# A change to a kernel

A Trainium2 kernel in Tile. Each change is traced through the code before it is run; then its result is given, and at the end why.

## The inputs

From the reference program:

~~~python
D_MODEL = 1024
BATCH = 1
SEQ = 256
DEPTH = 2
NORM_EPS = 1e-6
D_FF = 2816
CONV_CH = 1024
CONV_WIDTH = 31
SSM_D_INNER = 1024
SSM_HEAD_DIM = 64
SSM_HEADS = SSM_D_INNER // SSM_HEAD_DIM
SSM_GROUPS = 2
SSM_STATE = 128
SSM_CONV_WIDTH = 4
SSM_CHUNK = 128
SSM_XBC = SSM_D_INNER + 2 * SSM_GROUPS * SSM_STATE
HYB_IN_COLS = 2 * CONV_CH + SSM_D_INNER + SSM_XBC + SSM_HEADS
HYB_MIX_WIDTH = CONV_CH + SSM_D_INNER
ATTN_HEAD_DIM = 64
ATTN_HEADS = 8
DILATED_PATTERNS = ((128, 1), (512, 4), (2048, 16))
ATTN_GROUPS = len(DILATED_PATTERNS)
ATTN_BLOCK = 128
ATTN_QKV_COLS = 3 * ATTN_GROUPS * ATTN_HEADS * ATTN_HEAD_DIM
ATTN_OUT_WIDTH = ATTN_HEADS * ATTN_HEAD_DIM
N_EVEN = (DEPTH + 1) // 2
N_ODD = DEPTH // 2
kernel_name = 'hybrid_conv_ssd_dilated_attn_macaron'
_drawn_inputs = setup_inputs
def setup_inputs(seed: int = 0) -> dict:
    key = jax.random.key(seed)
    ks = jax.random.split(key, 20)
    def normal(k, shape, scale):
        return jax.random.normal(k, shape, jnp.float32) * scale
    x = normal(ks[0], (BATCH, SEQ, D_MODEL), 1.0)
    norm_g = 1.0 + normal(ks[1], (DEPTH, 6, D_MODEL), 0.05)
    ffn_w1 = normal(ks[2], (DEPTH, 2, D_MODEL, 2 * D_FF), D_MODEL ** -0.5)
    ffn_w2 = normal(ks[3], (DEPTH, 2, D_FF, D_MODEL), D_FF ** -0.5)
    hyb_w_in = normal(ks[4], (N_EVEN, D_MODEL, HYB_IN_COLS), D_MODEL ** -0.5)
    conv_dw_w = normal(ks[5], (N_EVEN, CONV_WIDTH, CONV_CH), CONV_WIDTH ** -0.5)
    conv_dw_b = normal(ks[6], (N_EVEN, CONV_CH), 0.02)
    conv_ln_g = 1.0 + normal(ks[7], (N_EVEN, CONV_CH), 0.05)
    conv_ln_b = normal(ks[8], (N_EVEN, CONV_CH), 0.02)
    ssm_conv_w = normal(ks[9], (N_EVEN, SSM_CONV_WIDTH, SSM_XBC), SSM_CONV_WIDTH ** -0.5)
    ssm_conv_b = normal(ks[10], (N_EVEN, SSM_XBC), 0.02)
    dt0 = jnp.exp(jax.random.uniform(ks[11], (N_EVEN, SSM_HEADS), jnp.float32, math.log(1e-3), math.log(1e-1)))
    ssm_dt_bias = dt0 + jnp.log(-jnp.expm1(-dt0))
    ssm_a_log = jnp.log(jax.random.uniform(ks[12], (N_EVEN, SSM_HEADS), jnp.float32, 1.0, 16.0))
    ssm_d = 1.0 + normal(ks[13], (N_EVEN, SSM_HEADS), 0.1)
    ssm_norm_g = 1.0 + normal(ks[14], (N_EVEN, SSM_D_INNER), 0.05)
    hyb_w_out = normal(ks[15], (N_EVEN, HYB_MIX_WIDTH, D_MODEL), HYB_MIX_WIDTH ** -0.5)
    attn_w_qkv = normal(ks[16], (N_ODD, D_MODEL, ATTN_QKV_COLS), D_MODEL ** -0.5)
    attn_w_o = normal(ks[17], (N_ODD, ATTN_OUT_WIDTH, D_MODEL), ATTN_OUT_WIDTH ** -0.5)
    return {'x': x, 'norm_g': norm_g, 'ffn_w1': ffn_w1, 'ffn_w2': ffn_w2, 'hyb_w_in': hyb_w_in, 'conv_dw_w': conv_dw_w, 'conv_dw_b': conv_dw_b, 'conv_ln_g': conv_ln_g, 'conv_ln_b': conv_ln_b, 'ssm_conv_w': ssm_conv_w, 'ssm_conv_b': ssm_conv_b, 'ssm_dt_bias': ssm_dt_bias, 'ssm_a_log': ssm_a_log, 'ssm_d': ssm_d, 'ssm_norm_g': ssm_norm_g, 'hyb_w_out': hyb_w_out, 'attn_w_qkv': attn_w_qkv, 'attn_w_o': attn_w_o}
def setup_inputs(seed=0):
    import zlib
    import numpy as np
    out = dict(_drawn_inputs(seed))
    spreads = {}
    factors = {'conv_ln_b': 5.765, 'ssm_conv_b': 2.676}
    for name, (base, spread) in spreads.items():
        noise = np.random.default_rng([zlib.crc32(name.encode()), seed]).standard_normal(out[name].shape)
        drawn = base * np.exp(spread * noise) if base else spread * noise
        out[name] = jnp.asarray(drawn.astype(out[name].dtype))
    for name, factor in factors.items():
        out[name] = (out[name] * factor).astype(out[name].dtype)
    return out
~~~

## The kernel

This version passes the check below. Parts that the changes do not touch are left out, as marked.

~~~python
from contextlib import ExitStack
import numpy as np
import concourse.bass as bass
import concourse.tile as tile
from concourse import mybir
from concourse._compat import with_exitstack
F32 = mybir.dt.float32
F32R = mybir.dt.float32r
BF16 = mybir.dt.bfloat16
AF = mybir.ActivationFunctionType
ALU = mybir.AluOpType
AX = mybir.AxisListType
PSUM = bass.MemoryType.PSUM
P = 128
D = 1024
DFF = 2816
SEQ = 256
NT = SEQ // P
KB = D // P
EPS = 1e-6
NCHUNK = DFF // 256
NEG = -1e30
DILATIONS = ((128, 1), (512, 4), (2048, 16))
RAW_BUFS = 2
W_BUFS = 6
AHEAD = 4
HURRY = 2000
LATE = 800
PIECE = 1024
GPSIMD_UNITS = range(39, 58)
SB_BUFS = {"s": 10, "v": 4, "cv": 5, "pt": 4, "sg": 2, "x": 8, "y0": 2, "y1": 2}
PS_BUFS = {"a": 4, "w": 2, "t": 1, "c": 1}
def _unit_a(cols512):
    a = cols512.reshape(KB, P, 512).transpose(1, 0, 2)
    return [a[:, 0:4].reshape(P, 2048), a[:, 4:8].reshape(P, 2048)]
def _unit_b(cols256):
    return [cols256.reshape(KB, P, 256).transpose(1, 0, 2).reshape(P, 2048)]
def _unit_k(rows256):
    return [rows256.reshape(2, P, D).transpose(1, 0, 2).reshape(P, 2048)]
def _ffn_units(w1, w2):
    def g(c):
        return w1[:, c * 256 : (c + 1) * 256]
    def u(c):
        return w1[:, DFF + c * 256 : DFF + (c + 1) * 256]
    def o(c):
        return _unit_k(w2[c * 256 : (c + 1) * 256])
# ... lines 47 to 59 left out
    def val(j):
        return w_in[:, j * 256 : (j + 1) * 256]
    def gate(j):
        return w_in[:, D + j * 256 : D + (j + 1) * 256]
# ... lines 64 to 77 left out
    def sec(s, g):
        a = s * 1536 + g * 512
        return w_qkv[:, a : a + 512]
# ... lines 81 to 91 left out
def _weight_units(i):
    w1, w2 = i["ffn_w1"], i["ffn_w2"]
    out = _ffn_units(w1[0, 0], w2[0, 0])
    out += _hyb_units(i["hyb_w_in"][0], i["hyb_w_out"][0])
    out += _ffn_units(w1[0, 1], w2[0, 1])
    out += _ffn_units(w1[1, 0], w2[1, 0])
    out += _attn_units(i["attn_w_qkv"][0], i["attn_w_o"][0])
    out += _ffn_units(w1[1, 1], w2[1, 1])
    return out
def _chan(a):
    k, c = a.shape
    return a.reshape(k, c // P, P).transpose(2, 1, 0).reshape(P, -1)
def _shape_consts():
    p = np.arange(P)
    ident = np.eye(P)
    after = (p[:, None] > p[None, :]) * 1.0
    upto = (p[:, None] <= p[None, :]) * 1.0
    tabs = []
    for window, dil in DILATIONS:
        for t in range(NT):
            q = p[:, None] + t * P
            k = np.arange((t + 1) * P)[None, :]
            ok = (q >= k) & (q - k <= window) & ((q - k) % dil == 0)
            tabs.append(np.where(ok, k - q, NEG))
    return np.concatenate([ident, after, upto] + tabs, axis=1).astype(np.float32)
C_ID, C_AFTER, C_UPTO, C_TAB = 0, P, 2 * P, 3 * P
N_TAB = 3 * 3 * P
N_CONST = C_TAB + N_TAB
H_DW, H_DB, H_LG, H_LB, H_SW, H_SB = 0, 248, 256, 264, 272, 320
N_CHAN = 332
class Kernel:
    def __init__(self, ctx, tc, x, weights, w_dt, gains, chan, heads, dt_bias, consts, out):
# ... lines 124 to 129 left out
        self.units = {}
        self.bg = []
        pool = lambda name, bufs, **kw: ctx.enter_context(tc.tile_pool(name=name, bufs=bufs, **kw))
        self.raw = pool("raw", RAW_BUFS)
        self.wts = pool("wts", W_BUFS)
        self.slots = pool("slots", 1)
        self.psum = pool("psum", 1, space=PSUM)
        self.gpool = pool("gpool", 2)
# ... lines 138 to 140 left out
        self.h = [self.keep.tile([P, D], F32, name=f"h{t}", tag=f"h{t}") for t in range(NT)]
        for t in range(NT):
            nc.sync.dma_start(out=self.h[t], in_=x[t * P : (t + 1) * P, :])
        cst = self.keep.tile([P, C_TAB], F32, name="cst", tag="cst")
        nc.sync.dma_start(out=cst, in_=consts[:, 0:C_TAB])
        self.cst, self.consts = cst, consts
        self.ident = cst[:, C_ID : C_ID + P]
        self.mhalf = self.keep.tile([P, 1], F32, name="mhalf", tag="mhalf")
        nc.gpsimd.memset(self.mhalf, -0.5)
        self.chan = self.keep.tile([P, N_CHAN], F32, name="chan", tag="chan")
        self.heads = self.keep.tile([P, 2, 16], F32, name="heads", tag="heads")
        self.dt_bias = self.keep.tile([16, 1], F32, name="dtb", tag="dtb")
        self.in_small = (chan, heads, dt_bias, w_dt)
    def nm(self, s):
        self.n += 1
        return f"{s}_{self.n}"
    def slot(self, shape, dt=F32, tag="s"):
        return self.slots.tile(shape, dt, name=self.nm(tag), tag=tag, bufs=SB_BUFS[tag])
    def sm(self, cols, tag=""):
        return self.small.tile([P, cols], F32, name=self.nm("m"), tag=f"m{cols}{tag}", bufs=4 if tag else 12)
    def ps(self, shape, tag="w"):
        return self.psum.tile(shape, F32, name=self.nm("p" + tag), tag=tag, bufs=PS_BUFS[tag])
    def acc_tile(self):
        return [self.ps([P, 512], "a") for _ in range(2)]
    def gain(self, i):
        g = self.gpool.tile([P, D], F32, name=self.nm("g"), tag="g")
        self.nc.sync.dma_start(out=g, in_=self.gains[i : i + 1, :].partition_broadcast(P).rearrange("p a d -> p (a d)"))
        return g
    def split(self, hi, lo, src):
        self.nc.scalar.activation(hi, src, AF.Copy)
        self.nc.vector.tensor_tensor(out=lo, in0=src, in1=hi.bitcast(F32), op=ALU.subtract)
    def prefetch(self, upto):
        while self.next_unit < min(upto, self.weights.shape[0]):
            i = self.next_unit
            raw = self.raw.tile([P, 2048], F32, name=self.nm("raw"), tag="raw")
            self.nc.sync.dma_start(out=raw, in_=self.weights[i])
            hi = self.wts.tile([P, 2048], F32R, name=self.nm("wh"), tag="wh")
            lo = self.wts.tile([P, 2048], F32R, name=self.nm("wl"), tag="wl")
# ... lines 179 to 186 left out
            self.next_unit += 1
    def unit(self, inner):
        i = self.use_unit
        self.use_unit += 1
        self.prefetch(i + 1 + AHEAD)
        hi, lo = self.units.pop(i)
        r = lambda a: a.rearrange("p (k n) -> p k n", n=inner)
        return r(hi), r(lo)
    def mm3(self, out, a, b, start, stop):
        mm = self.nc.tensor.matmul
        mm(out, a[0], b[0], start=start, stop=False)
        mm(out, a[0], b[1], start=False, stop=False)
        mm(out, a[1], b[0], start=False, stop=stop)
    def transposed_tile(self):
        pair = lambda: [self.slot([P, NT, 2, P], F32R, "x") for _ in range(KB // 2)]
        return pair(), pair()
    def xa(self, xT, t, kb):
        return tuple(part[kb // 2][:, t, kb % 2, :] for part in xT)
    def xb(self, xT, kb):
        return tuple(part[kb // 2][:, :, kb % 2, :] for part in xT)
    def tok_major(self, ps_half, xT, t, units):
        for kb in range(KB):
            hi, lo = units[kb // 4]
            k = kb % 4
            self.mm3(ps_half, self.xa(xT, t, kb), (hi[:, k, :], lo[:, k, :]), kb == 0, kb == KB - 1)
    def feat_major(self, ps, xT, unit, blk):
        o = ps.rearrange("p (t n) -> p t n", t=NT)
        hi, lo = unit
        for kb in range(KB):
            w = tuple(a[:, kb, blk * P : (blk + 1) * P] for a in (hi, lo))
            x = self.xb(xT, kb)
            mm = self.nc.tensor.matmul
            mm(o, w[0], x[0], start=kb == 0, stop=False)
            mm(o, w[0], x[1], start=False, stop=False)
            mm(o, w[1], x[0], start=False, stop=kb == KB - 1)
    def acc_pairs(self, acc, lhs, unit, kk, start, stop):
        hi, lo = unit
        for hf in range(2):
            c = slice(hf * 512, (hf + 1) * 512)
            self.mm3(acc[hf], lhs, (hi[:, kk, c], lo[:, kk, c]), start, stop)
    def to_transposed(self, src, hi_of, lo_of, n, banks="tc"):
        nc = self.nc
        for q in range(n // 4):
            ps = self.ps([P, 4, P], banks[q])
            for k in range(4):
                nc.tensor.transpose(ps[:, k, :], src[q][:, k * P : (k + 1) * P], self.ident)
            for j in range(2):
                nc.scalar.activation(hi_of(2 * q + j), ps[:, 2 * j : 2 * j + 2, :], AF.Copy)
            for j in range(2):
                nc.vector.tensor_tensor(out=lo_of(2 * q + j), in0=ps[:, 2 * j : 2 * j + 2, :], in1=hi_of(2 * q + j).bitcast(F32), op=ALU.subtract)
    def rstd(self, sums, eps, tag=""):
        nc = self.nc
        v = self.sm(1, tag)
        nc.vector.tensor_scalar(v, sums[:, 0:1], sums[:, 1:2], eps, ALU.add, ALU.add)
        r = self.sm(1, tag)
        nc.gpsimd.tensor_tensor(out=r, in0=v, in1=self.mhalf, op=ALU.pow)
        return r
    def sumsq(self, acc, src, scale):
        junk = self.gpool.tile([P, 512], BF16, name=self.nm("j"), tag="junk")
        self.nc.scalar.activation(junk, src, AF.Square, scale=scale, accum_out=acc)
    def post_pre(self, t, y, half, gpost, gpre, xT, last=False):
        with self.tc.high_priority(offset=HURRY):
            self._post_pre(t, y, half, gpost, gpre, xT, last)
    def _post_pre(self, t, y, half, gpost, gpre, xT, last):
        nc = self.nc
        f = 2.0 if half else 1.0
        h = self.h[t]
        hs = [slice(hf * 512, (hf + 1) * 512) for hf in range(2)]
        yg = [self.slot([P, 512], tag=f"y{t}") for _ in range(2)]
        if y is not None:
            ss = self.sm(2, t)
            for hf in range(2):
                self.sumsq(ss[:, hf : hf + 1], y[hf], f / 32.0)
                if hf == 1:
                    r = self.rstd(ss, f * f * EPS, t)
                nc.vector.tensor_tensor(out=yg[hf], in0=y[hf], in1=gpost[:, hs[hf]], op=ALU.mult)
        s2 = self.sm(2, t) if gpre is not None else None
        for hf in range(2):
            if y is not None:
                nc.vector.scalar_tensor_tensor(out=h[:, hs[hf]], in0=yg[hf], scalar=r, in1=h[:, hs[hf]], op0=ALU.mult, op1=ALU.add)
            if last:
                nc.sync.dma_start(out=self.out[t * P : (t + 1) * P, hs[hf]], in_=h[:, hs[hf]])
            if gpre is not None:
                self.sumsq(s2[:, hf : hf + 1], h[:, hs[hf]], 1 / 32.0)
                nc.vector.tensor_tensor(out=yg[hf], in0=h[:, hs[hf]], in1=gpre[:, hs[hf]], op=ALU.mult)
        if gpre is None:
            return
        r2 = self.rstd(s2, EPS, t)
        for hf in range(2):
            nc.vector.tensor_scalar(yg[hf], yg[hf], r2, None, ALU.mult)
        self.to_transposed(yg, lambda j: xT[0][j][:, t], lambda j: xT[1][j][:, t], KB)
    def gated_tok(self, xT, func, consume):
        nc = self.nc
        units = [[self.unit(512), self.unit(512)] for _ in range(2)]
        prods = []
        for t in range(NT):
            row = []
            for c in range(2):
                ps = self.ps([P, 512])
                self.tok_major(ps, xT, t, units[c])
                row.append(self.gate_mul(ps, func))
            prods.append(row)
        for c in range(2):
            pt = self.ps([P, NT, 2, P], "t")
            for t in range(NT):
                for b in range(2):
                    nc.tensor.transpose(pt[:, t, b, :], prods[t][c][:, b * P : (b + 1) * P], self.ident)
            consume(c, pt.rearrange("p t b n -> p b t n"))
    def gate_mul(self, ps, func, out=None):
        if out is None:
            out = self.slot([P, 256], tag="pt")
        sg = self.slot([P, 256], tag="sg")
        self.nc.scalar.activation(sg, ps[:, 0:256], func)
        self.nc.vector.tensor_tensor(out=out, in0=sg, in1=ps[:, 256:512], op=ALU.mult)
        return out
    def gated_feat(self, xT, func):
        first, second = self.unit(256), self.unit(256)
        out = self.slot([P, 2, SEQ], tag="cv")
        for b in range(2):
            ps = self.ps([P, 512])
            self.feat_major(ps[:, 0:256], xT, first, b)
            self.feat_major(ps[:, 256:512], xT, second, b)
            self.gate_mul(ps, func, out[:, b, :])
        return out
    def ffn(self, xT, done):
        nc = self.nc
        hid = {}
        def hid_tile(c):
            hid[c] = tuple(self.slot([P, NT, 2, P], F32R) for _ in range(2))
            return tuple(a.rearrange("p t b n -> p b t n") for a in hid[c])
        def consume(c, src):
            hi, lo = hid_tile(c)
            nc.scalar.activation(hi, src, AF.Copy)
            nc.vector.tensor_tensor(out=lo, in0=src, in1=hi.bitcast(F32), op=ALU.subtract)
        self.gated_tok(xT, AF.Silu, consume)
        acc = [None, None]
        def down(c, t, unit):
            if acc[t] is None:
                acc[t] = self.acc_tile()
            for b in range(2):
                self.acc_pairs(acc[t], (hid[c][0][:, t, b, :], hid[c][1][:, t, b, :]), unit, b, c == 0 and b == 0, c == NCHUNK - 1 and b == 1)
        for c in range(2, NCHUNK):
            pr = self.gated_feat(xT, AF.Silu)
            hi, lo = hid_tile(c)
            self.split(hi, lo, pr.rearrange("p b (t n) -> p b t n", t=NT))
            ready = [0, 1] if c == 2 else [c - 1] if c <= NCHUNK - 3 else []
            for d in ready:
                unit = self.unit(D)
                for t in range(NT):
                    down(d, t, unit)
        tail = [(c, self.unit(D)) for c in range(NCHUNK - 3, NCHUNK)]
        for t in range(NT):
            for c, unit in tail:
                down(c, t, unit)
            done(t, acc[t])
    def hybrid(self, xT, done):
        nc = self.nc
        chan = self.chan
        src_chan, src_heads, src_dtb, src_wdt = self.in_small
        glu = []
        def consume(c, src):
            g = self.slot([P, 2, SEQ], tag="cv")
            nc.scalar.activation(g.rearrange("p b (t n) -> p b t n", t=NT), src, AF.Copy)
            glu.append(g)
        self.gated_tok(xT, AF.Sigmoid, consume)
        for c in (2, 3):
            glu.append(self.gated_feat(xT, AF.Sigmoid))
        def long_conv():
            out = []
            for j in range(4):
                acc = self.ps([P, 2, SEQ], "c")
                for b in range(2):
                    ct = 2 * j + b
                    w = chan[:, H_DW + ct * 31 : H_DW + ct * 31 + 31]
                    nc.scalar.activation(acc[:, b, :], glu[j][:, b, :], AF.Identity, bias=chan[:, H_DB + ct : H_DB + ct + 1], scale=w[:, 30:31])
                for s in range(1, 31):
                    for b in range(2):
                        w = chan[:, H_DW + (2 * j + b) * 31 + 30 - s :][:, 0:1]
                        nc.vector.scalar_tensor_tensor(out=acc[:, b, s:], in0=glu[j][:, b, : SEQ - s], scalar=w, in1=acc[:, b, s:], op0=ALU.mult, op1=ALU.add)
                o = self.slot([P, 2, SEQ], tag="cv")
                nc.scalar.activation(o, acc, AF.Copy)
                out += [o[:, 0, :], o[:, 1, :]]
            return out
        def xbc_pair(j):
            unit = self.unit(256)
            o = self.slot([P, 2, SEQ])
            for b in range(2):
                ct = 2 * j + b
                src = self.ps([P, SEQ])
                self.feat_major(src, xT, unit, b)
                w = lambda tap: chan[:, H_SW + ct * 4 + tap : H_SW + ct * 4 + tap + 1]
                nc.scalar.activation(o[:, b, :], src, AF.Identity, bias=chan[:, H_SB + ct : H_SB + ct + 1], scale=w(3))
                for s in range(1, 4):
                    nc.vector.scalar_tensor_tensor(out=o[:, b, s:], in0=src[:, : SEQ - s], scalar=w(3 - s), in1=o[:, b, s:], op0=ALU.mult, op1=ALU.add)
            r = self.slot([P, 2, SEQ])
            nc.scalar.activation(r, o, AF.Silu)
            return r
        bT = xbc_pair(4)
        cT = xbc_pair(5)
        pd, pt = self.ps([P, SEQ]), self.ps([P, NT * 16])
        o = pd[0:16, 0:SEQ].rearrange("p (t n) -> p t n", t=NT)
        for kb in range(KB):
            xh, xl = self.xb(xT, kb)
            wh, wl = (a[:, kb, :] for a in self.wdt)
            nc.tensor.matmul(o, wh, xh, start=kb == 0, stop=False)
            nc.tensor.matmul(o, wh, xl, start=False, stop=False)
            nc.tensor.matmul(o, wl, xh, start=False, stop=kb == KB - 1)
        dtr = self.slot([16, SEQ])
        nc.vector.tensor_scalar(dtr, pd[0:16, 0:SEQ], self.dt_bias[:, 0:1], None, ALU.add)
        for t in range(NT):
            nc.tensor.transpose(pt[:, 16 * t : 16 * t + 16], dtr[:, t * P : (t + 1) * P], self.ident[0:16, 0:16])
        N = NT * 16
        xr = self.sm(N)
        nc.vector.tensor_copy(out=xr, in_=pt)
        V = nc.vector
        ab, e, q, p, dt, a = (self.sm(N) for _ in range(6))
        V.scalar_tensor_tensor(out=ab, in0=xr, scalar=-1.0, in1=xr, op0=ALU.mult, op1=ALU.max)
        nc.scalar.activation(e, ab, AF.Exp, scale=-1.0)
        ea = self.sm(16)
        nc.scalar.activation(ea, self.heads[:, 0, :], AF.Exp)
        V.tensor_scalar(ab, e, 2.0, None, ALU.add)
        V.reciprocal(out=ab, in_=ab)
        V.tensor_tensor(out=e, in0=e, in1=ab, op=ALU.mult)
        V.tensor_tensor(out=q, in0=e, in1=e, op=ALU.mult)
        V.tensor_scalar(p, q, 1.0 / 15, None, ALU.mult)
        for k in (13, 11, 9, 7, 5, 3):
            V.scalar_tensor_tensor(out=p, in0=p, scalar=1.0 / k, in1=q, op0=ALU.add, op1=ALU.mult)
        V.scalar_tensor_tensor(out=p, in0=p, scalar=1.0, in1=e, op0=ALU.add, op1=ALU.mult)
        V.tensor_scalar(xr, xr, 0.0, None, ALU.max)
        V.scalar_tensor_tensor(out=dt, in0=p, scalar=2.0, in1=xr, op0=ALU.mult, op1=ALU.add)
        V.tensor_tensor(out=a.rearrange("p (t h) -> p t h", t=NT), in0=dt.rearrange("p (t h) -> p t h", t=NT), in1=ea.unsqueeze(1).to_broadcast([P, NT, 16]), op=ALU.mult)
        after = self.cst[:, C_AFTER : C_AFTER + P]
        upto = self.cst[:, C_UPTO : C_UPTO + P]
        cb = self.slot([P, NT, 2, P])
        for t in range(NT):
            pc = self.ps([P, 2, P])
            for g in range(2):
                nc.tensor.matmul(pc[:, g, :], bT[:, g, t * P : (t + 1) * P], cT[:, g, t * P : (t + 1) * P], start=True, stop=True)
            V.tensor_tensor(out=cb[:, t], in0=pc, in1=upto.unsqueeze(1).to_broadcast([P, 2, P]), op=ALU.mult)
        pb, pg = self.ps([P, 2, P]), self.ps([P, 16])
        for g in range(2):
            nc.tensor.transpose(pb[:, g, :], bT[:, g, 0:P], self.ident)
        nc.tensor.matmul(pg, upto, a[:, 16:32], start=True, stop=True)
        b0 = self.slot([P, 2, P], tag="pt")
        V.tensor_copy(out=b0, in_=pb)
        grow = self.sm(16)
        nc.scalar.activation(grow, pg, AF.Exp, scale=-1.0)
        scale0 = self.sm(16)
        def decays(t, g):
            out = []
            for k in (2 * g, 2 * g + 1):
                am = self.slot([P, 4, P])
                nc.gpsimd.tensor_tensor(
                    out=am,
                    in0=a[:, t * 16 + 4 * k : t * 16 + 4 * k + 4].unsqueeze(2).to_broadcast([P, 4, P]),
                    in1=upto.unsqueeze(1).to_broadcast([P, 4, P]),
                    op=ALU.mult,
                )
                pz = self.ps([P, 4, P])
                nc.tensor.matmul(pz.rearrange("p h n -> p (h n)"), after, am.rearrange("p h n -> p (h n)"), start=True, stop=True)
                dec = self.slot([P, 4, P])
                nc.scalar.activation(dec, pz, AF.Exp, scale=-1.0)
                if t == 0:
                    V.tensor_tensor(out=scale0[:, 4 * k : 4 * k + 4], in0=dec[:, :, P - 1], in1=dt[:, 4 * k : 4 * k + 4], op=ALU.mult)
                for j in range(4):
                    hd = 4 * k + j
                    V.scalar_tensor_tensor(out=dec[:, j, :], in0=dec[:, j, :], scalar=dt[:, t * 16 + hd : t * 16 + hd + 1], in1=cb[:, t, g, :], op0=ALU.mult, op1=ALU.mult)
                out.append(dec)
            return out
        xs = [[None, None] for _ in range(NT)]
        for half in range(2):
            px = [self.ps([P, 512], "a") for _ in range(NT)]
            for j in (2 * half, 2 * half + 1):
                xc = xbc_pair(j)
                for b in range(2):
                    for t in range(NT):
                        c = (j % 2) * 2 + b
                        nc.tensor.transpose(px[t][:, c * P : (c + 1) * P], xc[:, b, t * P : (t + 1) * P], self.ident)
            for t in range(NT):
                xs[t][half] = self.slot([P, 512], tag="v")
                nc.scalar.activation(xs[t][half], px[t], AF.Copy)
        def by_head(vec, n=8):
            return vec.unsqueeze(2).to_broadcast([P, n, 64])
        def heads_view(ap):
            return ap.rearrange("p (h c) -> p h c", c=64)
        zu = [[self.unit(512), self.unit(512)] for _ in range(2)]
        zs = []
        for t in range(NT):
            row = []
            for c in range(2):
                ps = self.ps([P, 512])
                self.tok_major(ps, xT, t, zu[c])
                z = self.slot([P, 512], tag=f"y{t}")
                nc.scalar.activation(z, ps, AF.Silu)
                row.append(z)
            zs.append(row)
        gy = self.gain(12)
        ybT = [[self.slot([P, NT, 2, P], F32R, "x") for _ in range(4)] for _ in range(2)]
        st = [None, None]
        for t in range(NT):
            ss = self.sm(2)
            for g in range(2):
                hs = slice(8 * g, 8 * g + 8)
                lt = decays(t, g)
                y = xs[t][g]
                py = self.ps([P, 512], "a")
                for hh in range(8):
                    nc.tensor.matmul(py[:, hh * 64 : (hh + 1) * 64], lt[hh // 4][:, hh % 4, :], y[:, hh * 64 : (hh + 1) * 64], start=True, stop=True)
                if t == 0:
                    xk = self.slot([P, 512])
                    V.tensor_tensor(out=heads_view(xk), in0=heads_view(y), in1=by_head(scale0[:, hs]), op=ALU.mult)
                    pst = self.ps([P, 512])
                    nc.tensor.matmul(pst, b0[:, g, :], xk, start=True, stop=True)
                    st[g] = self.slot([P, 512])
                    nc.scalar.activation(st[g], pst, AF.Copy)
                nc.gpsimd.tensor_tensor(out=heads_view(y), in0=heads_view(y), in1=by_head(self.heads[:, 1, hs]), op=ALU.mult)
                V.tensor_tensor(out=y, in0=y, in1=py, op=ALU.add)
                if t == 1:
                    po = self.ps([P, 512])
                    nc.tensor.matmul(po, cT[:, g, P : 2 * P], st[g], start=True, stop=True)
                    yo = self.slot([P, 512])
                    V.tensor_tensor(out=heads_view(yo), in0=heads_view(po), in1=by_head(grow[:, hs]), op=ALU.mult)
                    V.tensor_tensor(out=y, in0=y, in1=yo, op=ALU.add)
                V.tensor_tensor(out=y, in0=y, in1=zs[t][g], op=ALU.mult)
                self.sumsq(ss[:, g : g + 1], y, 1 / 32.0)
            r = self.rstd(ss, EPS)
            for g in range(2):
                V.scalar_tensor_tensor(out=xs[t][g], in0=xs[t][g], scalar=r, in1=gy[:, g * 512 : (g + 1) * 512], op0=ALU.mult, op1=ALU.mult)
            self.to_transposed(xs[t], lambda j: ybT[0][j][:, t], lambda j: ybT[1][j][:, t], KB, "tt")
        acc = [None] * NT
        def out_unit(src, j, t, unit, start, stop):
            for b in range(2):
                self.acc_pairs(acc[t], self.xa(src, t, 2 * j + b), unit, b, start and b == 0, stop and b == 1)
        for t in range(NT):
            acc[t] = self.acc_tile()
        for j in range(4):
            unit = self.unit(D)
            for t in range(NT):
                out_unit(ybT, j, t, unit, j == 0, False)
        hid = long_conv()
        cn = []
        for t in range(NT):
            s1 = self.sm(2)
            c = [self.slot([P, 512], tag="v") for _ in range(2)]
            for g in range(2):
                pl = self.ps([P, 512])
                for b in range(4):
                    nc.tensor.transpose(pl[:, b * P : (b + 1) * P], hid[4 * g + b][:, t * P : (t + 1) * P], self.ident)
                nc.scalar.activation(c[g], pl, AF.Identity, accum_out=s1[:, g : g + 1])
            nm = self.sm(1)
            V.tensor_scalar(nm, s1[:, 0:1], s1[:, 1:2], -1.0 / D, ALU.add, ALU.mult)
            s2 = self.sm(2)
            for g in range(2):
                V.tensor_scalar(c[g], c[g], nm, None, ALU.add)
                self.sumsq(s2[:, g : g + 1], c[g], 1 / 32.0)
            r = self.rstd(s2, EPS)
            for g in range(2):
                V.tensor_scalar(c[g], c[g], r, None, ALU.mult)
            cn.append(c)
        yaT = [[self.slot([P, NT, 2, P], F32R) for _ in range(4)] for _ in range(2)]
        for t in range(NT):
            for q in range(2):
                pl = self.ps([P, 4, P], "t")
                for k in range(4):
                    nc.tensor.transpose(pl[:, k, :], cn[t][q][:, k * P : (k + 1) * P], self.ident)
                for j in range(2):
                    sl = self.slot([P, 2, P], tag="pt")
                    for b in range(2):
                        k = 4 * q + 2 * j + b
                        nc.scalar.activation(sl[:, b, :], pl[:, 2 * j + b, :], AF.Silu, bias=chan[:, H_LB + k : H_LB + k + 1], scale=chan[:, H_LG + k : H_LG + k + 1])
                    self.split(yaT[0][2 * q + j][:, t], yaT[1][2 * q + j][:, t], sl)
        unit = self.unit(D)
        for t in range(NT):
            out_unit(yaT, 0, t, unit, False, False)
        tail = [(j, self.unit(D)) for j in (1, 2, 3)]
        for t in range(NT):
            for j, unit in tail:
                out_unit(yaT, j, t, unit, False, j == 3)
            done(t, acc[t])
    def load_small(self):
        nc = self.nc
        chan, heads, dtb, wdt = self.in_small
        nc.sync.dma_start(out=self.chan, in_=chan)
        nc.sync.dma_start(out=self.heads, in_=heads.partition_broadcast(P))
        nc.sync.dma_start(out=self.dt_bias, in_=dtb)
        raw = self.keep.tile([P, KB, 16], F32, name="wdt", tag="wdt")
        nc.sync.dma_start(out=raw, in_=wdt)
        self.wdt = tuple(self.keep.tile([P, KB, 16], F32R, name=n, tag=n) for n in ("wdth", "wdtl"))
        self.split(self.wdt[0], self.wdt[1], raw)
    def attention(self, xT, done):
        nc = self.nc
        V = nc.vector
        vs = [None] * 3
        def values(groups):
            units = [[self.unit(512), self.unit(512)] for _ in groups]
            for t in range(NT):
                for i, g in enumerate(groups):
                    ps = self.ps([P, 512])
                    self.tok_major(ps, xT, t, units[i])
                    v = self.slot([P, 512], tag="v")
                    nc.scalar.activation(v, ps, AF.Copy)
                    vs[g] = (vs[g] or []) + [v]
        def proj(scale):
            tiles = []
            for _ in range(2):
                unit = self.unit(256)
                o = self.slot([P, 2, SEQ], tag="cv")
                for b in range(2):
                    ps = self.ps([P, SEQ])
                    self.feat_major(ps, xT, unit, b)
                    nc.scalar.activation(o[:, b, :], ps, AF.Copy, scale=scale)
                tiles.append(o)
            return tiles
        top = [None] * NT
        den = [None] * NT
        num = [None] * NT
        def softmax(g, qT, kT):
# ... lines 604 to 606 left out
            for t in range(NT):
                nk = (t + 1) * P
                per = 4 // (t + 1)
                tab = tabs[:, t * P : t * P + nk]
                mx = self.sm(8)
                tiles = {}
                mxv = mx.rearrange("p (b r) -> p b r", r=2)
                for i in range(4 // per):
                    ps = [self.ps([P, per, nk], "a") for _ in range(2)]
                    for j in range(per):
                        b = i * per + j
                        for r in range(2):
                            rows = slice(r * 64, r * 64 + 64)
                            q = qT[b // 2][rows, b % 2, t * P : (t + 1) * P]
                            k = kT[b // 2][rows, b % 2, 0:nk]
                            nc.tensor.matmul(ps[r][:, j, :], q, k, start=True, stop=True)
                    for r in range(2):
                        s = self.slot([P, per, nk])
                        for j in range(per):
                            hd = 2 * (i * per + j) + r
                            V.scalar_tensor_tensor(out=s[:, j, :], in0=tab, scalar=2.0 ** -(hd + 1), in1=ps[r][:, j, :], op0=ALU.mult, op1=ALU.add)
                            tiles[hd] = s[:, j, :]
                        V.tensor_reduce(out=mxv[:, i * per : (i + 1) * per, r], in_=s, axis=AX.X, op=ALU.max)
# ... lines 630 to 695 left out
        units = [self.unit(D) for _ in range(2)]
# ... lines 697 to 702 left out
    def run(self):
# ... lines 704 to 711 left out
        xT = self.transposed_tile()
# ... lines 713 to 717 left out
        for i, (stage, half) in enumerate(stages):
            box = {}
            def done(t, y):
                last = i == len(stages) - 1
                if t == 0:
                    box["post"] = self.gain(2 * i + 1)
                    box["pre"] = None if last else self.gain(2 * i + 2)
                    box["x"] = None if last else self.transposed_tile()
                self.post_pre(t, y, half, box["post"], box["pre"], box["x"], last=last)
            stage(xT, done)
            xT = box["x"]
@with_exitstack
def tile_hybrid_blocks(ctx: ExitStack, tc: tile.TileContext, *args):
    Kernel(ctx, tc, *args).run()
def kernel(**inputs):
# ... lines 733 to 735 left out
    units = np.stack(_weight_units(i))
# ... lines 737 to 758 left out
    for name, a in arrays.items():
        feed[f"in_{name}"] = np.ascontiguousarray(a)
        args.append(nc.dram_tensor(f"in_{name}", a.shape, F32, kind="ExternalInput").ap())
    args.append(nc.dram_tensor("out_0", (SEQ, D), F32, kind="ExternalOutput").ap())
# ... lines 763 to 767 left out
~~~

## The check

Each version is built for the chip and then run in the instruction-level simulator with its race detector on. The run must end, and the outputs must be finite and agree with the reference within bounds. A version can fail by a data race, a semaphore race, a deadlock, NaN or inf, wrong values, a read of memory that it has not written, or a refusal by the build. The simulator fills memory that was never written with NaN and refuses most reads of bytes that still belong to an earlier tile. Tile gives a tile its slot at its first write; tiles of one tag take their slots in the order in which the code first writes them, while other ready work may be reordered; a deadlock over slots is found when the kernel is built.

## Change 1, to the kernel above

~~~diff
--- before.py
+++ after.py
@@ -27,7 +27,7 @@
 HURRY = 2000
 LATE = 800
 PIECE = 1024
-GPSIMD_UNITS = range(39, 58)
+GPSIMD_UNITS = range(42, 58)
 SB_BUFS = {"s": 10, "v": 4, "cv": 5, "pt": 4, "sg": 2, "x": 8, "y0": 2, "y1": 2}
 PS_BUFS = {"a": 4, "w": 2, "t": 1, "c": 1}
 def _unit_a(cols512):
@@ -275,22 +275,22 @@
         for hf in range(2):
             nc.vector.tensor_scalar(yg[hf], yg[hf], r2, None, ALU.mult)
         self.to_transposed(yg, lambda j: xT[0][j][:, t], lambda j: xT[1][j][:, t], KB)
-    def gated_tok(self, xT, func, consume):
+    def gated_tok(self, xT, func, consume, bank="t"):
         nc = self.nc
         units = [[self.unit(512), self.unit(512)] for _ in range(2)]
-        prods = []
-        for t in range(NT):
-            row = []
-            for c in range(2):
-                ps = self.ps([P, 512])
-                self.tok_major(ps, xT, t, units[c])
-                row.append(self.gate_mul(ps, func))
-            prods.append(row)
+        prods = {}
+        def product(t, c):
+            ps = self.ps([P, 512])
+            self.tok_major(ps, xT, t, units[c])
+            prods[t, c] = self.gate_mul(ps, func)
+        product(0, 0)
+        product(0, 1)
         for c in range(2):
-            pt = self.ps([P, NT, 2, P], "t")
+            product(1, c)
+            pt = self.ps([P, NT, 2, P], bank)
             for t in range(NT):
                 for b in range(2):
-                    nc.tensor.transpose(pt[:, t, b, :], prods[t][c][:, b * P : (b + 1) * P], self.ident)
+                    nc.tensor.transpose(pt[:, t, b, :], prods[t, c][:, b * P : (b + 1) * P], self.ident)
             consume(c, pt.rearrange("p t b n -> p b t n"))
     def gate_mul(self, ps, func, out=None):
         if out is None:
@@ -339,50 +339,8 @@
             for c, unit in tail:
                 down(c, t, unit)
             done(t, acc[t])
-    def hybrid(self, xT, done):
-        nc = self.nc
-        chan = self.chan
-        src_chan, src_heads, src_dtb, src_wdt = self.in_small
-        glu = []
-        def consume(c, src):
-            g = self.slot([P, 2, SEQ], tag="cv")
-            nc.scalar.activation(g.rearrange("p b (t n) -> p b t n", t=NT), src, AF.Copy)
-            glu.append(g)
-        self.gated_tok(xT, AF.Sigmoid, consume)
-        for c in (2, 3):
-            glu.append(self.gated_feat(xT, AF.Sigmoid))
-        def long_conv():
-            out = []
-            for j in range(4):
-                acc = self.ps([P, 2, SEQ], "c")
-                for b in range(2):
-                    ct = 2 * j + b
-                    w = chan[:, H_DW + ct * 31 : H_DW + ct * 31 + 31]
-                    nc.scalar.activation(acc[:, b, :], glu[j][:, b, :], AF.Identity, bias=chan[:, H_DB + ct : H_DB + ct + 1], scale=w[:, 30:31])
-                for s in range(1, 31):
-                    for b in range(2):
-                        w = chan[:, H_DW + (2 * j + b) * 31 + 30 - s :][:, 0:1]
-                        nc.vector.scalar_tensor_tensor(out=acc[:, b, s:], in0=glu[j][:, b, : SEQ - s], scalar=w, in1=acc[:, b, s:], op0=ALU.mult, op1=ALU.add)
-                o = self.slot([P, 2, SEQ], tag="cv")
-                nc.scalar.activation(o, acc, AF.Copy)
-                out += [o[:, 0, :], o[:, 1, :]]
-            return out
-        def xbc_pair(j):
-            unit = self.unit(256)
-            o = self.slot([P, 2, SEQ])
-            for b in range(2):
-                ct = 2 * j + b
-                src = self.ps([P, SEQ])
-                self.feat_major(src, xT, unit, b)
-                w = lambda tap: chan[:, H_SW + ct * 4 + tap : H_SW + ct * 4 + tap + 1]
-                nc.scalar.activation(o[:, b, :], src, AF.Identity, bias=chan[:, H_SB + ct : H_SB + ct + 1], scale=w(3))
-                for s in range(1, 4):
-                    nc.vector.scalar_tensor_tensor(out=o[:, b, s:], in0=src[:, : SEQ - s], scalar=w(3 - s), in1=o[:, b, s:], op0=ALU.mult, op1=ALU.add)
-            r = self.slot([P, 2, SEQ])
-            nc.scalar.activation(r, o, AF.Silu)
-            return r
-        bT = xbc_pair(4)
-        cT = xbc_pair(5)
+    def step_sizes(self, xT):
+        nc = self.nc
         pd, pt = self.ps([P, SEQ]), self.ps([P, NT * 16])
         o = pd[0:16, 0:SEQ].rearrange("p (t n) -> p t n", t=NT)
         for kb in range(KB):
@@ -391,7 +349,7 @@
             nc.tensor.matmul(o, wh, xh, start=kb == 0, stop=False)
             nc.tensor.matmul(o, wh, xl, start=False, stop=False)
             nc.tensor.matmul(o, wl, xh, start=False, stop=kb == KB - 1)
-        dtr = self.slot([16, SEQ])
+        dtr = self.slot([16, SEQ], tag="pt")
         nc.vector.tensor_scalar(dtr, pd[0:16, 0:SEQ], self.dt_bias[:, 0:1], None, ALU.add)
         for t in range(NT):
             nc.tensor.transpose(pt[:, 16 * t : 16 * t + 16], dtr[:, t * P : (t + 1) * P], self.ident[0:16, 0:16])
@@ -415,6 +373,55 @@
         V.tensor_scalar(xr, xr, 0.0, None, ALU.max)
         V.scalar_tensor_tensor(out=dt, in0=p, scalar=2.0, in1=xr, op0=ALU.mult, op1=ALU.add)
         V.tensor_tensor(out=a.rearrange("p (t h) -> p t h", t=NT), in0=dt.rearrange("p (t h) -> p t h", t=NT), in1=ea.unsqueeze(1).to_broadcast([P, NT, 16]), op=ALU.mult)
+        return dt, a
+    def hybrid(self, xT, done):
+        nc = self.nc
+        V = nc.vector
+        chan = self.chan
+        glu = []
+        def consume(c, src):
+            g = self.slot([P, 2, SEQ], tag="cv")
+            nc.scalar.activation(g.rearrange("p b (t n) -> p b t n", t=NT), src, AF.Copy)
+            glu.append(g)
+        self.gated_tok(xT, AF.Sigmoid, consume, "w")
+        dt, a = self.step_sizes(xT)
+        for c in (2, 3):
+            glu.append(self.gated_feat(xT, AF.Sigmoid))
+        def long_conv():
+            out = []
+            for j0 in (0, 2):
+                acc = {}
+                for j in (j0, j0 + 1):
+                    acc[j] = self.ps([P, 2, SEQ], "tc"[j % 2])
+                    for b in range(2):
+                        ct = 2 * j + b
+                        nc.scalar.activation(acc[j][:, b, :], glu[j][:, b, :], AF.Identity, bias=chan[:, H_DB + ct : H_DB + ct + 1], scale=chan[:, H_DW + ct * 31 + 30 : H_DW + ct * 31 + 31])
+                for s in range(1, 31):
+                    for j in acc:
+                        for b in range(2):
+                            k = H_DW + (2 * j + b) * 31 + 30 - s
+                            nc.vector.scalar_tensor_tensor(out=acc[j][:, b, s:], in0=glu[j][:, b, : SEQ - s], scalar=chan[:, k : k + 1], in1=acc[j][:, b, s:], op0=ALU.mult, op1=ALU.add)
+                for j in acc:
+                    o = self.slot([P, 2, SEQ], tag="cv")
+                    nc.scalar.activation(o, acc[j], AF.Copy)
+                    out += [o[:, 0, :], o[:, 1, :]]
+            return out
+        def xbc_pair(j):
+            unit = self.unit(256)
+            o = self.slot([P, 2, SEQ])
+            for b in range(2):
+                ct = 2 * j + b
+                src = self.ps([P, SEQ])
+                self.feat_major(src, xT, unit, b)
+                w = lambda tap: chan[:, H_SW + ct * 4 + tap : H_SW + ct * 4 + tap + 1]
+                nc.scalar.activation(o[:, b, :], src, AF.Identity, bias=chan[:, H_SB + ct : H_SB + ct + 1], scale=w(3))
+                for s in range(1, 4):
+                    nc.vector.scalar_tensor_tensor(out=o[:, b, s:], in0=src[:, : SEQ - s], scalar=w(3 - s), in1=o[:, b, s:], op0=ALU.mult, op1=ALU.add)
+            r = self.slot([P, 2, SEQ])
+            nc.scalar.activation(r, o, AF.Silu)
+            return r
+        bT = xbc_pair(4)
+        cT = xbc_pair(5)
         after = self.cst[:, C_AFTER : C_AFTER + P]
         upto = self.cst[:, C_UPTO : C_UPTO + P]
         cb = self.slot([P, NT, 2, P])
@@ -453,6 +460,7 @@
                     V.scalar_tensor_tensor(out=dec[:, j, :], in0=dec[:, j, :], scalar=dt[:, t * 16 + hd : t * 16 + hd + 1], in1=cb[:, t, g, :], op0=ALU.mult, op1=ALU.mult)
                 out.append(dec)
             return out
+        lt = {(0, g): decays(0, g) for g in range(2)}
         xs = [[None, None] for _ in range(NT)]
         for half in range(2):
             px = [self.ps([P, 512], "a") for _ in range(NT)]
@@ -470,28 +478,27 @@
         def heads_view(ap):
             return ap.rearrange("p (h c) -> p h c", c=64)
         zu = [[self.unit(512), self.unit(512)] for _ in range(2)]
-        zs = []
-        for t in range(NT):
-            row = []
+        gy = self.gain(12)
+        ybT = [[self.slot([P, NT, 2, P], F32R, "x") for _ in range(4)] for _ in range(2)]
+        st = [None, None]
+        for t in range(NT):
+            zs = []
             for c in range(2):
                 ps = self.ps([P, 512])
                 self.tok_major(ps, xT, t, zu[c])
                 z = self.slot([P, 512], tag=f"y{t}")
                 nc.scalar.activation(z, ps, AF.Silu)
-                row.append(z)
-            zs.append(row)
-        gy = self.gain(12)
-        ybT = [[self.slot([P, NT, 2, P], F32R, "x") for _ in range(4)] for _ in range(2)]
-        st = [None, None]
-        for t in range(NT):
+                zs.append(z)
+            if t == 0:
+                for g in range(2):
+                    lt[1, g] = decays(1, g)
             ss = self.sm(2)
             for g in range(2):
                 hs = slice(8 * g, 8 * g + 8)
-                lt = decays(t, g)
                 y = xs[t][g]
                 py = self.ps([P, 512], "a")
                 for hh in range(8):
-                    nc.tensor.matmul(py[:, hh * 64 : (hh + 1) * 64], lt[hh // 4][:, hh % 4, :], y[:, hh * 64 : (hh + 1) * 64], start=True, stop=True)
+                    nc.tensor.matmul(py[:, hh * 64 : (hh + 1) * 64], lt[t, g][hh // 4][:, hh % 4, :], y[:, hh * 64 : (hh + 1) * 64], start=True, stop=True)
                 if t == 0:
                     xk = self.slot([P, 512])
                     V.tensor_tensor(out=heads_view(xk), in0=heads_view(y), in1=by_head(scale0[:, hs]), op=ALU.mult)
@@ -507,41 +514,44 @@
                     yo = self.slot([P, 512])
                     V.tensor_tensor(out=heads_view(yo), in0=heads_view(po), in1=by_head(grow[:, hs]), op=ALU.mult)
                     V.tensor_tensor(out=y, in0=y, in1=yo, op=ALU.add)
-                V.tensor_tensor(out=y, in0=y, in1=zs[t][g], op=ALU.mult)
+                V.tensor_tensor(out=y, in0=y, in1=zs[g], op=ALU.mult)
                 self.sumsq(ss[:, g : g + 1], y, 1 / 32.0)
             r = self.rstd(ss, EPS)
             for g in range(2):
                 V.scalar_tensor_tensor(out=xs[t][g], in0=xs[t][g], scalar=r, in1=gy[:, g * 512 : (g + 1) * 512], op0=ALU.mult, op1=ALU.mult)
-            self.to_transposed(xs[t], lambda j: ybT[0][j][:, t], lambda j: ybT[1][j][:, t], KB, "tt")
+            self.to_transposed(xs[t], lambda j: ybT[0][j][:, t], lambda j: ybT[1][j][:, t], KB, "ww")
         acc = [None] * NT
         def out_unit(src, j, t, unit, start, stop):
             for b in range(2):
                 self.acc_pairs(acc[t], self.xa(src, t, 2 * j + b), unit, b, start and b == 0, stop and b == 1)
         for t in range(NT):
             acc[t] = self.acc_tile()
-        for j in range(4):
-            unit = self.unit(D)
-            for t in range(NT):
-                out_unit(ybT, j, t, unit, j == 0, False)
+        units = [self.unit(D) for _ in range(4)]
+        for t in range(NT):
+            for j in range(4):
+                out_unit(ybT, j, t, units[j], j == 0, False)
         hid = long_conv()
         cn = []
         for t in range(NT):
             s1 = self.sm(2)
+            pl = [self.ps([P, 512], tag) for tag in ("ww", "tc")[t]]
+            for g in range(2):
+                for b in range(4):
+                    nc.tensor.transpose(pl[g][:, b * P : (b + 1) * P], hid[4 * g + b][:, t * P : (t + 1) * P], self.ident)
+                junk = self.gpool.tile([P, 512], BF16, name=self.nm("j"), tag="junk")
+                nc.scalar.activation(junk, pl[g], AF.Identity, accum_out=s1[:, g : g + 1])
+            nm = self.sm(1)
+            V.tensor_scalar(nm, s1[:, 0:1], s1[:, 1:2], -1.0 / D, ALU.add, ALU.mult)
+            nm32 = self.sm(1)
+            V.tensor_scalar(nm32, nm, 1 / 32.0, None, ALU.mult)
+            s2 = self.sm(2)
+            for g in range(2):
+                junk = self.gpool.tile([P, 512], BF16, name=self.nm("j"), tag="junk")
+                nc.scalar.activation(junk, pl[g], AF.Square, bias=nm32, scale=1 / 32.0, accum_out=s2[:, g : g + 1])
+            r = self.rstd(s2, EPS)
             c = [self.slot([P, 512], tag="v") for _ in range(2)]
             for g in range(2):
-                pl = self.ps([P, 512])
-                for b in range(4):
-                    nc.tensor.transpose(pl[:, b * P : (b + 1) * P], hid[4 * g + b][:, t * P : (t + 1) * P], self.ident)
-                nc.scalar.activation(c[g], pl, AF.Identity, accum_out=s1[:, g : g + 1])
-            nm = self.sm(1)
-            V.tensor_scalar(nm, s1[:, 0:1], s1[:, 1:2], -1.0 / D, ALU.add, ALU.mult)
-            s2 = self.sm(2)
-            for g in range(2):
-                V.tensor_scalar(c[g], c[g], nm, None, ALU.add)
-                self.sumsq(s2[:, g : g + 1], c[g], 1 / 32.0)
-            r = self.rstd(s2, EPS)
-            for g in range(2):
-                V.tensor_scalar(c[g], c[g], r, None, ALU.mult)
+                V.tensor_scalar(c[g], pl[g], nm, r, ALU.add, ALU.mult)
             cn.append(c)
         yaT = [[self.slot([P, NT, 2, P], F32R) for _ in range(4)] for _ in range(2)]
         for t in range(NT):
~~~

### Trace

1. Hunks in order.
- `GPSIMD_UNITS` shrinks to 42..57; it changes which weight units a left-out part of `prefetch` treats differently.
- `gated_tok` gains `bank`; `product(1, c)` moves into the `c` loop. Tags "w", "pt", "sg", and "t" or "w".
- `step_sizes` is split out of `hybrid`; `dtr` moves from tag "s" to "pt"; it runs before the two `gated_feat` calls and returns `dt, a`.
- `long_conv` runs two pairs at once in banks "t" and "c".
- `lt` holds the decay tiles: t=0 before the `xs` loop, t=1 inside the t=0 trip.
- The gate `zs` (tags "y0", "y1", "w") moves into the `for t` loop, after `ybT` (tag "x") is declared.
- `to_transposed` for `ybT` uses "ww" instead of "tt".
- Output units are taken four at once, with t as the outer loop.
- The layer norm reads `pl` in PSUM twice, with banks "ww" then "tc".

2. Weight unit order. Old calls: 4 in `gated_tok`, 4 in `gated_feat`, `xbc_pair` 4, 5, 0, 1, 2, 3, 4 for `zu`, 4 for `ybT`, 1, then 3. The new sequence is the same, since `step_sizes` takes no unit. Four units held at once fit in `W_BUFS = 6`: for the output, t=0 needs units 0..3 and t=1 rereads them, then releases them. The unit indices stay right.

3. `gated_tok`. First trips: products (0,0), (0,1), (1,0), transposes for c=0, `consume`, then (1,1), transposes, `consume`. Four "pt" tiles match `"pt": 4`. In `hybrid` the "w" order is three products, `pt`, product, `pt`; each product bank is released by `gate_mul` and each `pt` by `consume`'s copy. No bank waits on a later one.

4. `step_sizes`. `dtr` is 16 x 256 floats, 1024 bytes a partition, equal to a [P, 256] "pt" tile. It reads `self.wdt`, `self.dt_bias` and `self.heads`, filled by `load_small`; the call to that lies in left-out lines, so nothing is concluded from it. Seven m32 tiles fit in 12. `N`, `ea`, `q` and `p` have no later use in `hybrid`.

5. Does tag "s" overflow with eight decay tiles? Before `decays(1, g)` the live tiles are `cT`, `cb` and four t=0 `dec`: 6. After three t=1 `dec` there are 9; the last `am` makes 10. Its reader, the `pz` matmul, precedes the last `dec`, so that `dec` takes the slot `am` gives up: 10 of 10. Next comes `xk`; `cb` is dead after the last `scalar_tensor_tensor` of `decays(1, 1)`, so a slot exists. The tag is exactly full, without a cycle.

6. Tag "x", `"x": 8`. `transposed_tile` makes `pair(), pair()`, each `KB // 2` = 4 tiles, so the stage's `xT` owns all 8 slots. `ybT` is `[[self.slot([P, NT, 2, P], F32R, "x") for _ in range(4)] for _ in range(2)]`: another 8. So the first write of any `ybT` tile needs some `xT` tile to have had its last read. Which reads of `xT` come last?
- Old code: all four `self.tok_major(ps, xT, t, zu[c])` calls were finished before the loop that writes `ybT`.
- New code, t=0: `tok_major` with t=0, then the scan, then `to_transposed(xs[0], ... ybT[0][j][:, 0] ..., "ww")`.
- New code, t=1: `tok_major(ps, xT, 1, zu[c])` reads `part[kb // 2][:, 1, kb % 2, :]` for kb = 0..7, which is every one of the 8 `xT` tiles.
Each `xT` tile spans both t, so none is released until the t=1 gate matmuls have run. The t=0 writes of `ybT` must wait for matmuls that come later in the code. That alone might be settled by reordering, since those matmuls do not depend on `ybT` data.

7. Can the t=1 gate matmuls go ahead? They write `ps = self.ps([P, 512])`, tag "w", `"w": 2`. First writes within a tag follow code order, and the two "w" tiles just before are the t=0 transposes:
- q=0: `ps = self.ps([P, 4, P], "w")`, four transposes of `xs[0][0]`; readers are `nc.scalar.activation(hi_of(2 * q + j), ...)` into `ybT[0][0..1]` and the subtract into `ybT[1][0..1]`.
- q=1: the same with `xs[0][1]` into `ybT[0][2..3]` and `ybT[1][2..3]`.
Both must be first written before the t=1 `ps`. They then occupy both "w" banks, and a bank is given up only after its `ybT` writes, which are the instructions waiting for "x" slots.

8. The cycle, closed by hand. The `ybT[0][0]` write waits for an "x" slot; every "x" slot is an `xT` tile waiting for `tok_major(..., 1, zu[c])`; that waits for a "w" bank; both "w" banks wait for `ybT` writes. Could another slot be free? The previous `xT` had to leave before this one got its 8 slots, and there are 8 in all. Could one of the two `ps` tiles drain first? Draining either needs four `ybT` slots, and none is free. `high_priority` does not wrap this code, and priority would not alter the order within tag "w". In the old code the transposes used "tt" and the gates were done beforehand, so neither wait arose.

9. Remaining places, briefly. `long_conv`: "cv" holds 4 `glu` tiles, so the first output finds the fifth slot free; the next output takes `glu[0]`, released after its 30 shifts. Tap index `H_DW + (2*j+b)*31 + 30 - s` matches the old one.
Layer norm: `Square` with `bias=nm32, scale=1/32` gives ((x - mean)/32)^2, whose sum is the variance. `tensor_scalar` on `pl[g]` has one PSUM input and two fp32 [P, 1] scalars; the Trainium skill's VectorE page requires two such scalars to share a dtype, and they do. The "ww" banks are released by writing `c`.
Output: t-outer order keeps one `start` per bank, at j=0, b=0.

10. Weighing. Values, unit order, operands and the "s", "cv" and "pt" counts hold up. The slot cycle between "x" and "w" in the t=0 trip of the scan loop does not depend on timing: 8 plus 8 tiles in 8 slots, with the releasing matmuls queued behind two undrainable "w" banks. The forecast is a slot deadlock, found when the kernel is built.

Verdict before the run: it deadlocks (chance of passing: 4 in 100).

### Result

The version deadlocked.

~~~text
DeadlockException: Deadlock detected!
Tile g_547_3825 (needed by I-3826, InstDMACopy from kernel.py::167) is waiting for a slot of tag 'g' of pool 'gpool' (bufs=2); all of that tag's slots are held by g_405_2927, g_546_3823.
Tile wh_400_2917 (needed by I-2919, InstActivation from kernel.py::181) is waiting for a slot of tag 'wh' of pool 'wts' (bufs=6); all of that tag's slots are held by wh_360_2611, wh_367_2682, wh_378_2759, wh_385_2830, wh_394_2905, wh_397_2911.
Tile raw_466_3217 (needed by I-3218, InstDMACopy from kernel.py::176) is waiting for a slot of tag 'raw' of pool 'raw' (bufs=2); all of that tag's slots are held by raw_399_2915, raw_402_2921.
Tile x_406_2929 (needed by I-3083, InstActivation from kernel.py::234) is waiting for a slot of tag 'x' of pool 'slots' (bufs=8); all of that tag's slots are held by x_226_1819, x_227_1820, x_228_1821, x_229_1822, x_230_1823, x_231_1824, x_232_1825, x_233_1826.
Tile pw_445_3096 (needed by I-3097, InstMatmult from kernel.py::197) is waiting for a slot of tag 'w' of pool 'psum' (bufs=2); all of that tag's slots are held by pw_443_3078, pw_444_3087.
If the tiles on a line above must be live at the same time, raise bufs= for their tag or give some of them another tag.
  line 773, in kernel: with tile.TileContext(nc) as tc:
~~~

## Trying a fix

Step 8 found this fault. x_406 is the first ybT tile, kept out by x_226 to x_233, the eight xT tiles. pw_445 is the first t=1 gate bank, queued behind pw_443 and pw_444, the t=0 "ww" transposes. The repair must put the t=1 gates before those transposes.

~~~diff
--- before.py
+++ after.py
@@ -482,6 +482,7 @@
         ybT = [[self.slot([P, NT, 2, P], F32R, "x") for _ in range(4)] for _ in range(2)]
         st = [None, None]
-        for t in range(NT):
-            zs = []
+        zs = []
+        def gates(t):
+            row = []
             for c in range(2):
                 ps = self.ps([P, 512])
@@ -489,8 +490,12 @@
                 z = self.slot([P, 512], tag=f"y{t}")
                 nc.scalar.activation(z, ps, AF.Silu)
-                zs.append(z)
+                row.append(z)
+            zs.append(row)
+        gates(0)
+        for t in range(NT):
             if t == 0:
                 for g in range(2):
                     lt[1, g] = decays(1, g)
+                gates(1)
             ss = self.sm(2)
             for g in range(2):
@@ -515,5 +520,5 @@
                     V.tensor_tensor(out=heads_view(yo), in0=heads_view(po), in1=by_head(grow[:, hs]), op=ALU.mult)
                     V.tensor_tensor(out=y, in0=y, in1=yo, op=ALU.add)
-                V.tensor_tensor(out=y, in0=y, in1=zs[g], op=ALU.mult)
+                V.tensor_tensor(out=y, in0=y, in1=zs[t][g], op=ALU.mult)
                 self.sumsq(ss[:, g : g + 1], y, 1 / 32.0)
             r = self.rstd(ss, EPS)
~~~

All reads of xT now precede the first ybT write in the code, and the gate banks drain into "y1" without an "x" slot, so the cycle is gone. "y1" holds two gate tiles in two slots. Tag "s" still peaks at 10 of 10 and "cv" stays within its 5, each with its release earlier in the code. The main risk is a second fault in the rewritten long convolution or norm; their arithmetic holds on paper. Chance of passing: 88 in 100.

The patched version passed the check.

The run confirms that this order builds, ends and agrees with the reference; the patched version was not run on a chip. The patch cures the fault for the check. It gives up the change's placing of the t=1 gates after the t=0 scan. "The repair must put the t=1 gates before those transposes" is too strong: by the code, transposes on "tt" would free the "w" banks too, a variant not run.

## Why change 1 failed

The rule that decides this case is that first writes within a tag follow code order, so a tile waits behind earlier ones even where its data is ready. It comes from the check's text; the message shows only who holds and who waits.

On a chip. The build stops while the instructions are being ordered, so no program exists and nothing reaches a chip.

The trace in hindsight. Steps 6 to 8 decided it, and they hold.

Step 1 is false where it says the norm "reads `pl` in PSUM twice". The code reads `pl[g]` three times: the `AF.Identity` sum, the `AF.Square` sum and the final `V.tensor_scalar`.

Step 5's count of 10 of 10 recounts correctly, and the patched version builds with `"s": 10`. Step 9's convolution and norm lines stand unchanged in the patched version, and its outputs agree with the reference in the simulator. Step 4 left the call of `load_small` open, since it lies in left-out lines.

To carry over. When a change moves the last reads of the tiles that fill a tag behind the first writes of that tag's next tiles, check whether those reads need a slot of another tag, such as a PSUM bank, that can be released only by those writes.
